# A change to a kernel

A Trainium2 kernel in raw Bass. Each change is traced through the code before it is run; then its result is given, and at the end why.

## The inputs

From the reference program:

~~~python
D_MODEL = 1024
BATCH = 1
SEQ = 1024
DEPTH = 2
HEAD_DIM = 64
ROPE_THETA = 500000.0
ROT_DIM = HEAD_DIM // 4
GRID_W = 64
EPS = 1e-6
NEG_INF = -1e30
QBLK = 128
A_HEADS = 3 * D_MODEL // (4 * HEAD_DIM)
A_WIDTH = A_HEADS * HEAD_DIM
A_PATTERNS = ((128, 1), (512, 4), (2048, 16))
B_GROUP_DIM = 64
B_GROUPS = D_MODEL // (4 * B_GROUP_DIM)
B_WIDTH = B_GROUPS * B_GROUP_DIM
B_CHUNK = 128
EVEN_IN = 3 * A_WIDTH + 2 * B_WIDTH
C_HEADS = D_MODEL // (2 * HEAD_DIM)
C_Q_RANK = D_MODEL // 4
C_KV_RANK = D_MODEL // 8
C_NOPE = HEAD_DIM
C_ROPE = HEAD_DIM // 2
C_V = HEAD_DIM
D_HEADS = D_MODEL // (2 * HEAD_DIM)
D_KV_HEADS = 2
D_GROUP = D_HEADS // D_KV_HEADS
D_THETA = 10000.0
ODD_IN = C_Q_RANK + C_KV_RANK + C_ROPE + (D_HEADS + 2 * D_KV_HEADS) * HEAD_DIM
N_EXPERTS = 16
EC_FACTOR = 2
EXPERT_FF = 512
DEPTH_2 = 1
CTX_LEN = 256
ATTN_WIDTH = D_MODEL // 2
N_Q_HEADS = ATTN_WIDTH // HEAD_DIM
N_KV_HEADS = N_Q_HEADS // 4
Q_PER_KV = N_Q_HEADS // N_KV_HEADS
WINDOW = 128
def setup_inputs(seed=0):
    out = dict(first_inputs(seed))
    for name, value in second_inputs(seed + 1).items():
        if name != "x":
            out[name + "_2"] = value
    return out
def setup_inputs(seed=0):
    import zlib
    import numpy as np
    out = dict(_drawn_inputs(seed))
    spreads = {}
    factors = {'norm_mix': 3.118,
     'even_gmlp_norm': 4.011,
     'even_b_spatial': 4.119,
     'odd_cq_norm': 8.0,
     'odd_ckv_norm': 8.0,
     'odd_dq_norm': 8.0,
     'odd_dk_norm': 8.0,
     'final_norm': 2.789,
     'ctx_2': 4.941,
     'norm1_g_2': 3.662,
     'sink_2': 8.0,
     'decay_w0_2': 3.373,
     'decay_w2_2': 3.79,
     'k_k_2': 64.0,
     'lnx_w_2': 64.0,
     'lnx_b_2': 200.0,
     'norm2_g_2': 8.0}
    for name, (base, spread) in spreads.items():
        noise = np.random.default_rng([zlib.crc32(name.encode()), seed]).standard_normal(out[name].shape)
        drawn = base * np.exp(spread * noise) if base else spread * noise
        out[name] = jnp.asarray(drawn.astype(out[name].dtype))
    for name, factor in factors.items():
        out[name] = (out[name] * factor).astype(out[name].dtype)
    return out
~~~

## The kernel

This version passes the check below. Parts that the changes do not touch are left out, as marked.

~~~python
from contextlib import ExitStack, contextmanager
import numpy as np
import concourse.bass as bass
from concourse import mybir
F32 = mybir.dt.float32
F32R = mybir.dt.float32r
U32 = mybir.dt.uint32
ALU = mybir.AluOpType
ACT = mybir.ActivationFunctionType
AX = mybir.AxisListType
P = 128
D = 1024
S = 1024
TILES = S // P
KT = D // P
# ... lines 16 to 18 left out
BANK = 512
# ... lines 20 to 22 left out
N_EXPERTS, CAP, FF = 16, 128, 512
CTX = 256
LNX_EPS = 1e-5 * 64
RW_CH = 4
T_ALL = CTX + S
CHUNK = 64
PARTS = [(0, 0), (0, 1), (1, 0)]
# ... lines 30 to 43 left out
def stage(nc, *names):
    STAGES[0] += 1
    sems = [nc.alloc_semaphore(f"{n}_s{STAGES[0]}") for n in names]
    with nc.Block(no_gpsimd_drain=True) as block:
        yield (block, *sems)
    nc.clear_and_free_semaphores(sems)
    nc.all_engine_barrier()
class Chip:
    def __init__(self, nc, dram):
        self.nc, self.dram, self.n = nc, dram, 0
        self.psum = nc.alloc_psum_tensor("psum", [P, 8, BANK], F32)
        self.dump = None
    def at(self, name, kb, shape, dt=F32):
        self.n += 1
        nbytes = int(np.prod(shape[1:])) * 4
        assert ARENA + kb * KB + nbytes <= 229344, (name, kb, shape)
        return self.nc.alloc_sbuf_tensor_at(f"{name}_{self.n}", shape, dt, offset=ARENA + int(kb * KB))
def bcast(ap, shape):
    return ap.to_broadcast(shape)
def load(c, pairs, small=False):
    with stage(c.nc, "tables_loaded") as (block, loaded):
        @block.sync
        def _(sp):
            for dst, src in pairs:
                sp.dma_start(dst, src, allow_slow_non_contiguous=small).then_inc(loaded, 16)
            sp.wait_ge(loaded, 16 * len(pairs))
def norm_rows(c, src, dst, tiles, gain, scr):
# ... lines 71 to 74 left out
    with stage(nc, "gain_loaded", "squares_summed", "roots_taken", "rows_scaled", "dve_step") as (
            block, gain_loaded, summed, roots, scaled, dve_step):
        @block.sync
        def _(sp):
            sp.dma_start(gain_b[:], gain.partition_broadcast(P)).then_inc(gain_loaded, 16)
            sp.wait_ge(gain_loaded, 16)
        @block.scalar
        def _(act):
            for t in range(tiles):
                if t >= 2:
                    act.wait_ge(summed, t - 1)
                act.activation(sq[:, t % 2], src[:, t], ACT.Square, accum_out=st[:, 0, t:t + 1]).then_inc(summed, 1)
            act.wait_ge(summed, tiles)
            act.activation(st[:, 1], st[:, 0], ACT.Sqrt, scale=1.0 / D, bias=c.eps[:, 0:1]).then_inc(roots, 1)
        @block.vector
        def _(dve):
# ... lines 91 to 94 left out
            for t in range(tiles):
                dve.scalar_tensor_tensor(dst[:, t], src[:, t], st[:, 2, t:t + 1], gain_b[:],
                                         ALU.mult, ALU.mult).then_inc(scaled, 1)
            dve.wait_ge(scaled, tiles)
def transposes(c, groups):
    nc, ps = c.nc, c.psum
    n = len(groups)
    with stage(nc, "block_transposed", "act_copied", "dve_copied") as (block, done, act_copied, dve_copied):
        @block.tensor
        def _(pe):
            for i, (srcs, dst, _, _) in enumerate(groups):
                if i >= 8:
                    pe.wait_ge(act_copied if i % 2 else dve_copied, (i - 8) // 2 + 1)
                w = dst.shape[0]
                for j, s in enumerate(srcs):
                    last = pe.transpose(ps[0:w, i % 8, j * P:(j + 1) * P], s, c.ident[:])
                last.then_inc(done, 1)
        def copy(i, eng):
            srcs, dst, scale, shift = groups[i]
# ... lines 114 to 120 left out
        def _(act):
            for i in range(1, n, 2):
                src, dst, scale, shift = copy(i, act)
                if scale is None:
                    act.activation(dst, src, ACT.Copy).then_inc(act_copied, 1)
                else:
                    act.activation(dst, src, ACT.Identity, bias=shift, scale=scale).then_inc(act_copied, 1)
        @block.vector
        def _(dve):
            for i in range(0, n, 2):
                src, dst, scale, shift = copy(i, dve)
                if scale is None:
                    dve.tensor_copy(dst, src).then_inc(dve_copied, 1)
                else:
                    dve.tensor_scalar(dst, src, scale, shift, ALU.mult, ALU.add).then_inc(dve_copied, 1)
def rows_to_cols(c, rows, cols, tiles, chunks, col0=0, scale=None, shift=None):
    groups = []
    for half in range(0, tiles, 4):
# ... lines 139 to 145 left out
def cols_in_parts(c, rows, cols, tiles, chunks, turned, scale=None, shift=None):
    ps = c.psum
    groups = [(h, k) for h in range(0, tiles, 4) for k in range(chunks)]
    with stage(c.nc, "block_transposed", "value_ready", "high_ready", "low_ready") as (block, done, value, high, low):
        @block.tensor
        def _(pe):
            for i, (h, k) in enumerate(groups):
                if i >= 8:
                    pe.wait_ge(low if scale is None else value, i - 7)
                for j in range(min(4, tiles - h)):
                    last = pe.transpose(ps[:, i % 8, j * P:(j + 1) * P], rows[:, h + j, k * P:(k + 1) * P],
                                        c.ident[:])
                last.then_inc(done, 1)
# ... lines 159 to 164 left out
        def _(act):
            for i in range(len(groups)):
                k, n, src, hi, _ = place(i)
                act.wait_ge(done, i + 1)
                if scale is not None:
                    if i >= 2:
                        act.wait_ge(low, i - 1)
                    act.activation(src, ps[:, i % 8, 0:n], ACT.Identity, bias=shift[:, k:k + 1],
                                   scale=scale[:, k:k + 1]).then_inc(value, 1)
                    act.wait_ge(value, i + 1)
                act.activation(hi, src, ACT.Copy).then_inc(high, 1)
        @block.vector
        def _(dve):
            for i in range(len(groups)):
                _, _, src, hi, lo = place(i)
                dve.wait_ge(high, i + 1)
                dve.tensor_tensor(lo, src, hi.bitcast(F32), ALU.subtract).then_inc(low, 1)
def linear(c, kt, units, weights, ring, evacuate):
    nc, ps = c.nc, c.psum
    on_act, act_evacuate, dve_evacuate = evacuate
    before = {u: sum(1 for v in range(u) if on_act(v) == on_act(u)) for u in range(len(units))}
# ... lines 186 to 188 left out
    with stage(nc, "unit_summed", "act_evacuated", "dve_evacuated", *names) as (
            block, summed, act_evac, dve_evac, *loaded):
        @block.sync
        def _(sp):
            for w, pairs in enumerate(weights):
                if w >= slots:
                    sp.wait_ge(summed, last_use[w - slots] + 1)
                dst, src = pairs(ring[w % slots])
                sp.dma_start(dst, src).then_inc(loaded[w % slots], 16)
        @block.tensor
        def _(pe):
            for u, (w, operands, shape) in enumerate(units):
                if weights:
                    pe.wait_ge(loaded[w % slots], 16 * (w // slots + 1))
# ... lines 203 to 210 left out
        def _(act):
            for u, (_, _, shape) in enumerate(units):
                if on_act(u):
                    act.wait_ge(summed, u + 1)
                    act_evacuate(u, act, ps[0:shape[0], u % 8, 0:shape[1]]).then_inc(act_evac, 1)
        @block.vector
        def _(dve):
            for u, (_, _, shape) in enumerate(units):
                if not on_act(u):
                    dve.wait_ge(summed, u + 1)
                    dve_evacuate(u, dve, ps[0:shape[0], u % 8, 0:shape[1]]).then_inc(dve_evac, 1)
# ... lines 222 to 226 left out
        weights.append(lambda slot, a=a, b=b: (slot[:, :, 0:b - a], w_rows[:, :, a:b]))
# ... lines 228 to 239 left out
def attention(c, works, scale, tiles_kb, widths, sink=None):
    nc, ps = c.nc, c.psum
    n = len(works)
    biased = works[0][3] is not None
    at = lambda name, off, shape: c.at(name, tiles_kb + off, shape)
# ... lines 245 to 248 left out
    with stage(nc, "scores_ready", "max_ready", "probs_ready", "probs_turned", "act_turned", "dve_turned",
# ... lines 250 to 256 left out
        def _(pe):
            def scores(i):
                q, pieces, _, _, _, _ = works[i]
# ... lines 260 to 265 left out
            def turn(i):
                m = len(works[i][2])
                pe.wait_ge(probs_ready, i + 1)
                if i >= 1:
                    pe.wait_ge(act_turned, i)
# ... lines 271 to 274 left out
                last.then_inc(turned, 1)
            def weigh(i):
                v = works[i][2]
                pe.wait_ge(act_turned, i + 1)
# ... lines 279 to 293 left out
        def _(act):
            def probs(i):
                w = widths(i)
                act.wait_ge(max_ready, i + 1)
                if i >= 2:
                    act.wait_ge(turned, i - 1)
# ... lines 300 to 307 left out
            for i in range(n):
                if i + 1 < n:
                    probs(i + 1)
                act.wait_ge(turned, i + 1)
# ... lines 312 to 314 left out
                act.activation(pt_b[:, i % 2, 0:m, :].rearrange("p a b -> p (a b)"), PT(0)[:, 0:m * P],
                               ACT.Copy).then_inc(act_turned, 1)
        @block.vector
        def _(dve):
# ... lines 319 to 344 left out
            for i in range(n):
# ... lines 346 to 349 left out
                dve.wait_ge(turned, i + 1)
# ... lines 351 to 359 left out
def even_mixer(c, x, w):
    nc, dram = c.nc, c.dram
# ... lines 362 to 377 left out
    with stage(nc, "dve_step") as (block, dve_step):
        @block.vector
        def _(dve):
            step = Step(dve, dve_step)
            cos = c.rope_cos[:, :, 0:8].unsqueeze(2).to_broadcast([P, TILES, 24, 8])
            sin = c.rope_sin[:, :, 0:8].unsqueeze(2).to_broadcast([P, TILES, 24, 8])
            rope(step, dve, heads[:, :, :, 0:8], heads[:, :, :, 8:16], cos, sin, [t[:] for t in tmp])
# ... lines 385 to 388 left out
    ag = c.at("mix_rows", 118, [P, TILES, D])
# ... lines 390 to 411 left out
    ps = c.psum
    with stage(nc, "mixed", "gated") as (block, mixed, gated):
        @block.tensor
        def _(pe):
            for g in range(G):
                pe.matmul(ps[:, g, :].rearrange("p (t e) -> p t e", e=64), wsT[:, g], vv[:, :, g, :],
                          start=True, stop=True).then_inc(mixed, 1)
        @block.vector
        def _(dve):
            for g in range(G):
                dve.wait_ge(mixed, g + 1)
                dve.scalar_tensor_tensor(ag[:, :, A_WIDTH + g * 64:A_WIDTH + (g + 1) * 64],
                                         ps[:, g, :].rearrange("p (t e) -> p t e", e=64), bs[:, g:g + 1],
                                         u[:, :, g * 64:(g + 1) * 64], ALU.add, ALU.mult).then_inc(gated, 1)
# ... lines 426 to 428 left out
def group_norm_rows(c, x, gain, tiles, groups, width, kb):
    sq = c.at("squares", kb, [P, tiles, groups, width])
    st = c.at("stats", kb + tiles * groups * width * 4 / KB, [P, 3, tiles, groups])
    with stage(c.nc, "sums_ready", "roots_ready", "dve_step") as (block, sums, roots, dve_step):
        @block.vector
        def _(dve):
            step = Step(dve, dve_step)
            step(dve.tensor_tensor(sq[:], x, x, ALU.mult))
            dve.tensor_reduce(st[:, 0], sq[:], AX.X, ALU.add).then_inc(sums, 1)
            dve.wait_ge(roots, 1)
            step(dve.reciprocal(st[:, 2], st[:, 1]))
            step(dve.tensor_tensor(x, x, st[:, 2].unsqueeze(3).to_broadcast([P, tiles, groups, width]), ALU.mult))
            step(dve.tensor_tensor(x, x, gain, ALU.mult))
        @block.scalar
        def _(act):
            act.wait_ge(sums, 1)
            act.activation(st[:, 1], st[:, 0], ACT.Sqrt, scale=1.0 / width, bias=c.eps[:, 0:1]).then_inc(roots, 1)
# ... lines 446 to 452 left out
def experts(c, x, layer):
    nc, dram, ps = c.nc, c.dram, c.psum
    hn = c.at("h_rows", 38, [P, TILES, D])
    hT = c.at("h_cols", 70, [P, KT, S])
    norm_rows(c, x, hn, TILES, dram["norm_ffn"][layer], 102)
# ... lines 458 to 465 left out
    gates = c.at("gates", 4.5, [P, N_EXPERTS])
    tokens = c.at("tokens", 4.625, [P, N_EXPERTS], U32)
    h_dram, x_dram = dram["h_scratch"], dram["x_scratch"]
    with stage(nc, "stored", "router_loaded", "logits_ready", "max_off", "exp_ready", "aff_ready", "turned",
               "best_ready", "best_turned", "dve_step") as (
            block, stored, router_loaded, logits_ready, max_off, exp_ready, aff_ready, turned, best_ready,
            best_turned, dve_step):
        @block.sync
        def _(sp):
            sp.dma_start(wr[:], dram["moe_w_router"][layer].rearrange("(k p) e -> p k e", p=P))\
              .then_inc(router_loaded, 16)
            sp.dma_start(h_dram.rearrange("(t p) d -> p t d", p=P), hn[:]).then_inc(stored, 16)
            sp.dma_start(x_dram.rearrange("(t p) d -> p t d", p=P), x[:]).then_inc(stored, 16)
            sp.wait_ge(stored, 32)
        @block.tensor
        def _(pe):
# ... lines 482 to 488 left out
            for t in range(TILES):
                last = pe.transpose(ps[0:16, 1 + t // 4, (t % 4) * P:(t % 4 + 1) * P], lg[:, t], c.ident[:])
            last.then_inc(turned, 1)
            pe.wait_ge(best_ready, 1)
            pe.transpose(ps[:, 3, 0:16], best[:], c.ident[0:16, 0:16])
            pe.transpose(ps[:, 3, 16:32], bestf[:], c.ident[0:16, 0:16]).then_inc(best_turned, 1)
        @block.scalar
        def _(act):
            act.wait_ge(max_off, 1)
            act.activation(lg[:], lg[:], ACT.Exp).then_inc(exp_ready, 1)
        @block.vector
        def _(dve):
            step = Step(dve, dve_step)
            flat = ps[:, 0, 0:128].rearrange("p (t e) -> p t e", e=16)
            wide = lambda a: a.unsqueeze(2).to_broadcast([P, TILES, 16])
            dve.wait_ge(logits_ready, 1)
            step(dve.tensor_reduce(sm[:, 0], flat, AX.X, ALU.max))
            dve.tensor_tensor(lg[:], flat, wide(sm[:, 0]), ALU.subtract).then_inc(max_off, 1)
            dve.wait_ge(exp_ready, 1)
            step(dve.tensor_reduce(sm[:, 0], lg[:], AX.X, ALU.add))
            step(dve.reciprocal(sm[:, 1], sm[:, 0]))
            dve.tensor_tensor(lg[:], lg[:], wide(sm[:, 1]), ALU.mult).then_inc(aff_ready, 1)
            dve.wait_ge(turned, 1)
            step(dve.tensor_copy(aff[:], ps[0:16, 1:3, :].rearrange("p a b -> p (a b)")))
            for r in range(CAP // 8):
                b = best[:, r * 8:(r + 1) * 8]
                step(dve.max(b, aff[:]))
                step(dve.max_index(besti[:, r * 8:(r + 1) * 8], b, aff[:]))
                step(dve.match_replace(aff[:], b, aff[:], -1.0))
            dve.tensor_copy(bestf[:], besti[:]).then_inc(best_ready, 1)
            dve.wait_ge(best_turned, 1)
            step(dve.tensor_copy(gates[:], ps[:, 3, 0:16]), dve.tensor_copy(tokens[:], ps[:, 3, 16:32]))
# ... lines 521 to 552 stand in the diff
                if e >= 2:
                    pool.wait_ge(turned, e - 1)
                pool.indirect_dma_start(xs[:, e % 2], None, h_dram,
                                        bass.IndirectOffsetOnAxis(tokens[:, e:e + 1], 0)).then_inc(pk[e % 2], 16)
            pick(0)
# ... lines 558 to 565 stand in the diff
                                        compute_op=ALU.add).then_inc(scattered, 16)
            pool.wait_ge(scattered, 16 * NE)
        @block.tensor
        def _(pe):
# ... lines 570 to 648 stand in the diff
    hn = c.at("h_rows", 134, [P, TILES, D])
    hT = c.at("h_cols", 38, [P, KT, S])
    norm_rows(c, x, hn, TILES, dram["norm_mix"][1], 180)
    rows_to_cols(c, hn, hT, TILES, KT)
    low = c.at("latent_rows", 118, [P, TILES, 416])
    dqk = c.at("d_rows", 131, [P, TILES, 768])
    dv = c.at("dv_rows", 155, [P, TILES, 128])
    spans = [(0, 416), (416, 928), (928, 1184)]
    def copy_out(s, t, act, p):
        if s == 0:
            return act.activation(low[:, t], p, ACT.Copy)
        if s == 1:
            return act.activation(dqk[:, t, 0:512], p, ACT.Copy)
        act.activation(dqk[:, t, 512:640], p[:, 0:128], ACT.Copy)
        return act.activation(dv[:, t], p[:, 128:256], ACT.Copy)
    linear_rows(c, hT, KT, dram["odd_w_in"][0], spans, 70, 3, TILES, lambda s: True, copy_out, None)
    gains = c.at("norm_gains", 38, [P, 512])
    load(c, [(gains[:, 0:256], dram["odd_cq_norm"][0].partition_broadcast(P)),
             (gains[:, 256:384], dram["odd_ckv_norm"][0].partition_broadcast(P)),
             (gains[:, 384:448], dram["odd_dq_norm"][0].partition_broadcast(P)),
             (gains[:, 448:512], dram["odd_dk_norm"][0].partition_broadcast(P))])
    wide = lambda a, g, w: a.unsqueeze(1).unsqueeze(1).to_broadcast([P, TILES, g, w])
    group_norm_rows(c, low[:, :, 0:256].unsqueeze(2), wide(gains[:, 0:256], 1, 256), TILES, 1, 256, 40)
    group_norm_rows(c, low[:, :, 256:384].unsqueeze(2), wide(gains[:, 256:384], 1, 128), TILES, 1, 128, 40)
# ... lines 673 to 677 left out
    with stage(c.nc, "dve_step") as (block, dve_step):
        @block.vector
        def _(dve):
# ... lines 681 to 684 left out
            kr = low[:, :, 384:416].unsqueeze(2)
# ... lines 686 to 689 left out
    mix = c.at("mix_rows", 175, [P, TILES, D])
# ... lines 691 to 702 left out
    rows_to_cols(c, low, lowT, TILES, 3)
# ... lines 704 to 707 left out
    linear(c, 2, [(0, lambda slot, k, t=t, h=h: (lowT[:, k, t * P:(t + 1) * P], wq[:, k, h * 384:(h + 1) * 384]), (P, 384))
                  for h in range(2) for t in range(TILES)], [], [None],
           (lambda u: True,
            lambda u, act, p: act.activation(q[:, u % 8, (u // 8) * 384:(u // 8 + 1) * 384], p, ACT.Copy), None))
    qr = q[:].rearrange("p t (h e) -> p t h e", e=96)
    tmp = [c.at("rope_tmp", 84 + 4 * i, [P, TILES, 8, 16]) for i in range(4)]
    with stage(c.nc, "dve_step") as (block, dve_step):
        @block.vector
        def _(dve):
            step = Step(dve, dve_step)
            rope(step, dve, qr[:, :, :, 64:80], qr[:, :, :, 80:96], table(c.rope_cos, 8, 24, 8),
                 table(c.rope_sin, 8, 24, 8), [t[:] for t in tmp])
# ... lines 720 to 726 left out
    def split_kv(u, dve, p):
# ... lines 728 to 730 left out
        dve.tensor_copy(kcr[:, t, 4 * h:4 * h + 4, 64:96], low[:, t, 384:416].unsqueeze(1).to_broadcast([P, 4, 32]))
        return dve.tensor_copy(vcr[:, t, 4 * h:4 * h + 4, :], p4[:, :, 64:128])
    linear(c, 1, [(0, lambda slot, k, t=t, h=h: (lowT[:, 2, t * P:(t + 1) * P], wkv[:, h * 512:(h + 1) * 512]), (P, 512))
# ... lines 734 to 744 left out
def second_block(c, x):
    nc, dram, ps = c.nc, c.dram, c.psum
# ... lines 747 to 756 left out
    with stage(nc, "cleared", "loaded", "turned", "copied") as (block, cleared, loaded, turned, copied):
        @block.gpsimd
        def _(pool):
            pool.memset(va[:], 0.0).then_inc(cleared, 1)
            pool.memset(vb[:], 0.0).then_inc(cleared, 1)
        @block.sync
        def _(sp):
            sp.wait_ge(cleared, 2)
            for r, src in rows:
                sp.dma_start(va[r:r + src.shape[0], :], src).then_inc(loaded, 16)
            for tap in range(3):
                cw = dram["conv_w_2"][0, tap]
                sp.dma_start(vb[14 * tap:14 * tap + 12, :], flat(cw[0:1536])).then_inc(loaded, 16)
                sp.dma_start(vb[14 * tap + 12:14 * tap + 13, 0:64], cw[1536:1600].unsqueeze(0)).then_inc(loaded, 16)
                sp.dma_start(vb[14 * tap + 13:14 * tap + 14, 0:96], cw[1600:1696].unsqueeze(0)).then_inc(loaded, 16)
        @block.tensor
        def _(pe):
            pe.wait_ge(loaded, 16 * (len(rows) + 9))
            pe.transpose(ps[:, 0, 0:P], va[:], c.ident[:])
            pe.transpose(ps[:, 1, 0:P], vb[:], c.ident[:]).then_inc(turned, 1)
        @block.vector
        def _(dve):
            dve.wait_ge(turned, 1)
            dve.tensor_copy(conv[:], ps[:, 1, 0:42])
            dve.tensor_copy(vT[:, 0:48], ps[:, 0, 0:48])
            dve.tensor_copy(vT[:, 64:92], ps[:, 0, 64:92]).then_inc(copied, 1)
            dve.wait_ge(copied, 1)
        @block.scalar
        def _(act):
            act.wait_ge(copied, 1)
            act.activation(vT[:, 48:64], ps[:, 0, 48:64], ACT.Silu).then_inc(copied, 1)
            act.wait_ge(copied, 2)
    cond = vT[:, 48:64].rearrange("p (a k) -> p k a", k=KT)
    w_ada = dram["w_ada_2"][0].rearrange("(k p) n -> p k n", p=P)
    ring = [c.at("weights", 38 + 16 * i, [P, KT, BANK]) for i in range(4)]
    linear(c, KT, [(u // 4, lambda slot, k, u=u: (slot[:, k, (u % 4) * P:(u % 4 + 1) * P], cond[:, k]), (P, 2))
                   for u in range(48)],
           [lambda slot, w=w: (slot[:], w_ada[:, :, w * BANK:(w + 1) * BANK]) for w in range(12)], ring,
# ... lines 795 to 800 left out
        def _(dve):
            step = Step(dve, dve_step)
            step(dve.tensor_scalar(mods[:, 0], mod3[:, 1, :, 0], 1.0, None, ALU.add),
                 dve.tensor_scalar(mods[:, 1], mod3[:, 1, :, 1], 1.0, None, ALU.add),
                 dve.tensor_scalar(mods[:, 2], mod3[:, 4, :, 0], 1.0, None, ALU.add))
# ... lines 806 to 838 left out
        def _(sp):
            sp.dma_start(dram["h_scratch"].rearrange("(k p) s -> p k s", p=P), hT[:]).then_inc(stored, 16)
            sp.dma_start(dram["x_scratch"].rearrange("(t p) d -> p t d", p=P), x[:]).then_inc(stored, 16)
            sp.wait_ge(stored, 32)
        @block.vector
        def _(dve):
            step = Step(dve, dve_step)
            rope(step, dve, heads[:, :, 0:10, 0:32], heads[:, :, 0:10, 32:64], table(c.rope_cos),
                 table(c.rope_sin), [t[:] for t in tmp])
            step(dve.tensor_copy(qk[:, :, 640:704], qk[:, :, 576:640]),
                 dve.tensor_copy(qk[:, :, 704:768], qk[:, :, 512:576]))
# ... lines 850 to 858 left out
        def _(dve):
            Step(dve, dve_step)(dve.tensor_scalar(sinks[:, 0], sinks[:, 1], float(HD) ** 0.5, None, ALU.mult))
    works = []
    for h in range(8):
        r, kv = slice(64 * (h % 2), 64 * (h % 2) + 64), h // 4
        kc = 4 if h % 2 == kv else 5
        for t in range(TILES):
            a, b = max(t - 1, 0), min(t + 2, TILES)
            n = (b - a) * P
            first = min(n, 256)
            pieces = [(0, qkT[r, kc, 0:CTX]), (CTX, qkT[r, kc, CTX + a * P:CTX + a * P + first])]
# ... lines 870 to 886 left out
    W = 256
# ... lines 888 to 891 left out
    sg = c.at("gates", 150, [P, 2, 2, W])
# ... lines 893 to 897 left out
    with stage(nc, "weights_loaded_0", "weights_loaded_1", "products_ready", "sigmoids_ready", "branches_gated",
               "merged") as (block, l0, l1, products, sigmoids, gated, merged):
        loaded = (l0, l1)
        @block.sync
        def _(sp):
            for n in range(NW):
# ... lines 904 to 906 left out
                for dst, src in ((wgt[:, n % 2, 0], gates_a), (wgt[:, n % 2, 1], gates_r),
                                 (wbr[:, n % 2, 0], wa), (wbr[:, n % 2, 1], wr)):
                    sp.dma_start(dst, src[:, :, cols]).then_inc(loaded[n % 2], 16)
        @block.tensor
        def _(pe):
            for i in range(NW * TILES):
                n, t = divmod(i, TILES)
                pe.wait_ge(loaded[n % 2], 64 * (n // 2 + 1))
# ... lines 915 to 928 left out
        def _(act):
            for i in range(NW * TILES):
                act.wait_ge(products, i + 1)
                if i >= 2:
                    act.wait_ge(gated, i - 1)
                for j in range(2):
                    act.activation(sg[:, i % 2, j], ps[:, 4 * (i % 2) + j, 0:W], ACT.Sigmoid).then_inc(sigmoids, 1)
# ... lines 936 to 955 left out
            def _(dve):
                dve.tensor_copy(spread[:, j], mod3[:, i, :, 0].unsqueeze(2).to_broadcast([P, KT, P]))\
                   .then_inc(spread_out, 1)
                dve.wait_ge(spread_out, 1)
# ... lines 960 to 979 left out
        def _(dve):
            dve.tensor_copy(g2k[:], g2[:]).then_inc(moved, 1)
            dve.wait_ge(moved, 1)
# ... lines 983 to 989 left out
def mlp(c, x, h, up_raw, down_raw, up, down, hidden, act_tmp, gated, gate):
    nc, dram, ps = c.nc, c.dram, c.psum
    steps = 4 * D // 256
    w_up = dram["w_mlp_up_2"][0].rearrange("(k p) n -> p k n", p=P)
    w_down = dram["w_mlp_down_2"][0].rearrange("(s k p) n -> s p k n", p=P, k=2)
    with stage(nc, "up_loaded_0", "up_loaded_1", "down_loaded_0", "down_loaded_1", "up_high", "up_split",
# ... lines 996 to 1001 left out
        def _(sp):
            for s in range(steps):
                if s >= 2:
                    sp.wait_ge(up_split, s - 1)
                sp.dma_start(up_raw[:, s % 2], w_up[:, :, s * 256:(s + 1) * 256]).then_inc(up_loaded[s % 2], 16)
                if s >= 2:
                    sp.wait_ge(down_split, s - 1)
                sp.dma_start(down_raw[:, s % 2], w_down[s]).then_inc(down_loaded[s % 2], 16)
        @block.tensor
        def _(pe):
            def do_up(s):
                pe.wait_ge(up_split, s + 1)
                for i in range(4):
                    half, f = i // 2, i % 2
# ... lines 1016 to 1023 left out
            def do_down(s):
                pe.wait_ge(down_split, s + 1)
                for i in range(16):
                    u = 16 * s + i
                    t, half = i // 2, i % 2
# ... lines 1029 to 1037 left out
                    last.then_inc(down_done, 1)
# ... lines 1039 to 1044 left out
        def _(act):
            def up_hi(s):
# ... lines 1047 to 1049 left out
                act.activation(up[:, 0], up_raw[:, s % 2], ACT.Copy).then_inc(up_high, 1)
            def down_hi(s):
                act.wait_ge(down_loaded[s % 2], 16 * (s // 2 + 1))
                if s >= 1:
                    act.wait_ge(down_done, 16 * s)
                act.activation(down[:, 0], down_raw[:, s % 2], ACT.Copy).then_inc(down_high, 1)
            def square(s, half):
                for i in (2 * half, 2 * half + 1):
# ... lines 1058 to 1065 left out
                    if s >= 1:
                        act.wait_ge(down_done, 16 * (s - 1) + 8 * (half + 1))
                    act.activation(hidden[:, 0, i % 2, half * 512:(half + 1) * 512], act_tmp[:, 1, i % 2],
                                   ACT.Copy).then_inc(hidden_high, 1)
# ... lines 1070 to 1082 left out
        def _(dve):
# ... lines 1084 to 1098 left out
            def add(s, tiles):
                for i in range(2 * tiles[0], 2 * tiles[-1] + 2):
                    u = 16 * s + i
                    t, cols = i // 2, slice((i % 2) * 512, (i % 2 + 1) * 512)
                    dve.wait_ge(down_done, u + 1)
# ... lines 1104 to 1129 left out
def rwkv(c, hT, hcT, w_in, conv, vT):
    nc, dram, ps = c.nc, c.dram, c.psum
# ... lines 1132 to 1140 left out
    with stage(nc, "weights_loaded_0", "weights_loaded_1", "edges_cleared", "summed", "copied", "convolved",
               "dve_step") as (block, l0, l1, edges, summed, copied, convolved, dve_step):
        loaded = (l0, l1)
        @block.sync
        def _(sp):
            for w, (a, b) in enumerate(cuts):
                if w >= 2:
                    sp.wait_ge(summed, 3 * 4 * (w - 1))
                sp.dma_start(ring[w % 2][:, :, 0:b - a], rw_w[:, :, a:b]).then_inc(loaded[w % 2], 16)
        @block.gpsimd
        def _(pool):
            for col in (0, CTX + 1, T_ALL + 2):
                pool.memset(ub[:, :, col:col + 1], 0.0).then_inc(edges, 1)
        @block.tensor
        def _(pe):
            for j in range(14):
                w = j // 4
                pe.wait_ge(loaded[w % 2], 16 * (w // 2 + 1))
                o = starts[j] - 768 - 512 * w
                for i, (a, b, _) in enumerate(parts):
                    u = 3 * j + i
                    if u >= 6:
                        pe.wait_ge(copied, u - 5)
# ... lines 1164 to 1169 left out
        def _(act):
            for j in range(14):
                if j >= 2:
                    act.wait_ge(convolved, j - 1)
                for i, (a, b, o) in enumerate(parts):
                    u = 3 * j + i
                    act.wait_ge(summed, u + 1)
                    act.activation(ub[0:widths[j], j % 2, o:o + b - a], ps[0:widths[j], u % 6, 0:b - a], ACT.Copy)\
                       .then_inc(copied, 1)
        @block.vector
        def _(dve):
            step = Step(dve, dve_step)
            dve.wait_ge(edges, 3)
            for j in range(14):
                dve.wait_ge(copied, 3 * j + 3)
# ... lines 1185 to 1208 left out
    with stage(nc, "squared", "summed", "rooted", "dve_step", "normalised") as (
            block, squared, summed, rooted, dve_step, normalised):
        pieces = [(j, a, min(a + 512, T_ALL)) for j in range(4) for a in range(0, T_ALL, 512)]
# ... lines 1212 to 1223 left out
        def _(pe):
            pe.wait_ge(squared, 1)
            for i, (j, a, b) in enumerate(pieces):
                if i >= 8:
                    pe.wait_ge(normalised, i - 7)
                pe.matmul(ps[:, i % 8, 0:b - a], blocks[:], sq[:, j, a:b], start=True, stop=True).then_inc(summed, 1)
        @block.scalar
        def _(act):
            act.wait_ge(normalised, len(pieces))
            act.activation(sq[:], sq[:], ACT.Sqrt).then_inc(rooted, 1)
# ... lines 1234 to 1239 left out
    half = c.at("half_biases", 36.625, [P, 16])
# ... lines 1241 to 1251 left out
        (b.lw, b.F, b.e1, b.e2, b.e3, b.rate, b.kd, b.bt, b.kt, b.bb, b.kb, b.rk) = (
            c.at(name, 6 + 14 * g + n, [P, 2, P]) for n, name in enumerate((
                "log_decay", "running_log", "exp_after", "exp_before", "exp_inverse", "rate", "key", "b_scaled",
                "k_scaled", "b_to_end", "k_to_end", "r_times_key")))
# ... lines 1256 to 1274 left out
        def _(act):
            act.activation(rw[0:32, 12, :], rw[0:32, 12, :], ACT.Tanh).then_inc(tanh_done, 1)
            act.wait_ge(tanh_done, 1)
# ... lines 1278 to 1307 left out
        def _(act):
            act.activation(hg, hg, ACT.Sigmoid).then_inc(gate_open, 1)
            act.wait_ge(variance, 1)
            act.activation(st[:, 1], st[:, 0], ACT.Sqrt, scale=1.0 / 64, bias=lneps[:, 0:1]).then_inc(root, 1)
        @block.tensor
        def _(pe):
            pe.wait_ge(gate_open, 1)
            for t in range(TILES):
                pe.matmul(ps[:, t, :], rw[0:96, 13, CTX + t * P:CTX + (t + 1) * P], g2[:], start=True, stop=True)\
                  .then_inc(gates_ready, 1)
# ... lines 1318 to 1340 left out
    for _ in range(lag):
# ... lines 1342 to 1346 left out
def scan(c, d, tiles, m):
    nc, ps = c.nc, c.psum
    (rw, vrow, y, sc, ka, half, rks, mk, keep, m1, m1T, w2, lm, eye, kk, r_, k_, DEC) = (m[n] for n in (
        "rw vrow y sc ka half rks mk keep m1 m1T w2 lm eye kk r_ k_ DEC").split())
# ... lines 1351 to 1358 left out
    slot = lambda par, jj: 2 * par + jj
# ... lines 1360 to 1603 left out
                    dve.tensor_tensor(b.kt[:], b.kd[:], b.e3[:], ALU.mult).then_inc(s["scaled"], 1)
# ... lines 1605 to 1687 left out
    before, after = np.where(k >= q, 0, NEG), np.where(k <= q, 0, NEG)
# ... lines 1689 to 1708 left out
def constants():
# ... lines 1710 to 1712 left out
    half = np.arange(P) // 64
# ... lines 1714 to 1718 left out
def build(nc, dram, out, dump=None, last=None, only=None):
# ... lines 1720 to 1723 left out
    c.ident = c.at("identity", 0, [P, P])
# ... lines 1725 to 1730 left out
        def _(pool):
            pool.memset(c.eps[:], EPS).then_inc(eps_set, 1)
            pool.wait_ge(eps_set, 1)
# ... lines 1734 to 1752 left out
        def _(sp):
            sp.dma_start(out[0].rearrange("(t p) d -> p t d", p=P), rows[:]).then_inc(result_stored, 16)
            sp.wait_ge(result_stored, 16)
# ... lines 1756 to 1759 left out
    arrays, dram = {}, {}
# ... lines 1761 to 1763 left out
        dram[name] = nc.dram_tensor("in_" + name, a.shape, F32, kind="ExternalInput").ap()
    for name in ("h_scratch", "x_scratch"):
        dram[name] = nc.dram_tensor(name, (S, D), F32).ap()
# ... lines 1767 to 1769 left out
~~~

## The check

Each version is built for the chip and then run in the instruction-level simulator with its race detector on. The run must end, and the outputs must be finite and agree with the reference within bounds. A version can fail by a data race, a semaphore race, a deadlock, NaN or inf, wrong values, a read of memory that it has not written, or a refusal by the build. The simulator fills memory that was never written with NaN and refuses most reads of bytes that still belong to an earlier tile.

## Change 1, to the kernel above

~~~diff
--- before.py
+++ after.py
@@ -521,32 +521,43 @@
     if c.dump:
         c.dump("gates", gates)
     NE = N_EXPERTS
-    wg = c.at("w_gate", 38, [P, 2, KT, FF])
-    wu = c.at("w_up", 70, [P, 2, KT, FF])
-    wd = c.at("w_down", 102, [P, 2, 4, D])
-    xs = c.at("picked", 134, [P, 2, D])
-    xT = c.at("picked_cols", 142, [P, 2, KT, P])
-    sg = c.at("silu_gate", 150, [P, 2, FF])
-    ac = c.at("activated", 154, [P, 2, FF])
-    aT = c.at("activated_cols", 158, [P, 2, 4, P])
-    y = c.at("expert_out", 162, [P, 2, D])
-    with stage(nc, "gate_up_loaded_0", "gate_up_loaded_1", "down_loaded_0", "down_loaded_1", "picked_0", "picked_1",
-               "picked_turned", "picked_copied", "gate_up_done", "silu_done", "activated", "act_turned",
-               "act_copied", "down_done", "scaled_dve", "scattered", "scaled_act") as (
-            block, gu0, gu1, dn0, dn1, pk0, pk1, turned, copied, gate_up, silu, activated, aturned, acopied, down,
-            scaled, scattered, scaled_act):
-        gu, dn, pk = (gu0, gu1), (dn0, dn1), (pk0, pk1)
+    RAW_SLOTS, PART_SLOTS = 6, 5
+    raw = c.at("weights_raw", 38, [P, RAW_SLOTS, 4, BANK])
+    part = c.at("weight_parts", 38 + 8 * RAW_SLOTS, [P, PART_SLOTS, 2, 4, BANK], F32R)
+    kb = 38 + 8 * RAW_SLOTS + 16 * PART_SLOTS
+    xs = c.at("picked", kb, [P, 2, D])
+    xT = c.at("picked_parts", kb + 8, [P, 2, KT, P], F32R)
+    sg = c.at("silu_gate", kb + 16, [P, FF])
+    ac = c.at("activated", kb + 18, [P, FF])
+    aT = c.at("activated_parts", kb + 20, [P, 2, 4, P], F32R)
+    y = c.at("expert_out", kb + 24, [P, 2, D])
+    pieces = []
+    for e in range(NE + 1):
+        if e < NE:
+            pieces += [("gate", e, 0), ("gate", e, 1), ("up", e, 0), ("up", e, 1)]
+        if e >= 1:
+            pieces += [("down", e - 1, 0), ("down", e - 1, 1)]
+    at_piece = {q: n for n, q in enumerate(pieces)}
+    AHEAD = PART_SLOTS - 1
+    def source(kind, e, h):
+        if kind == "down":
+            return dram["moe_w_down"][layer, e].rearrange("(h k p) n -> h p k n", p=P, k=2)[h]
+        return dram["moe_w_" + kind][layer, e].rearrange("(h k p) f -> h p k f", p=P, k=4)[h]
+    with stage(nc, "picked_0", "picked_1", "picked_turned", "picked_high", "picked_low", "high_ready", "low_ready",
+               "piece_used", "silu_done", "activated", "act_turned", "act_high", "act_low", "scaled", "scattered",
+               *[f"piece_loaded_{i}" for i in range(RAW_SLOTS)]) as (
+            block, pk0, pk1, turned, picked_high, picked_low, high, low, used, silu, activated, aturned, act_high,
+            act_low, scaled, scattered, *loaded):
+        pk = (pk0, pk1)
         @block.sync
         def _(sp):
-            for e in range(NE):
-                b = e % 2
-                if e >= 2:
-                    sp.wait_ge(gate_up, e - 1)
-                sp.dma_start(wg[:, b], dram["moe_w_gate"][layer, e].rearrange("(k p) f -> p k f", p=P)).then_inc(gu[b], 16)
-                sp.dma_start(wu[:, b], dram["moe_w_up"][layer, e].rearrange("(k p) f -> p k f", p=P)).then_inc(gu[b], 16)
-                if e >= 2:
-                    sp.wait_ge(down, e - 1)
-                sp.dma_start(wd[:, b], dram["moe_w_down"][layer, e].rearrange("(k p) f -> p k f", p=P)).then_inc(dn[b], 16)
+            for n, q in enumerate(pieces):
+                if n >= RAW_SLOTS:
+                    sp.wait_ge(low, n - RAW_SLOTS + 1)
+                slot = raw[:, n % RAW_SLOTS]
+                if q[0] == "down":
+                    slot = slot.rearrange("p (k g) f -> p k (g f)", g=2)
+                sp.dma_start(slot, source(*q)).then_inc(loaded[n % RAW_SLOTS], 16)
         @block.gpsimd
         def _(pool):
             def pick(e):
@@ -558,8 +569,7 @@
             for e in range(NE):
                 if e + 1 < NE:
                     pick(e + 1)
-                pool.wait_ge(scaled, e + 1)
-                pool.wait_ge(scaled_act, e + 1)
+                pool.wait_ge(scaled, 2 * e + 2)
                 if e >= 1:
                     pool.wait_ge(scattered, 16 * e)
                 pool.indirect_dma_start(x_dram, bass.IndirectOffsetOnAxis(tokens[:, e:e + 1], 0), y[:, e % 2], None,
@@ -570,79 +580,114 @@
             def turn(e):
                 pe.wait_ge(pk[e % 2], 16 * (e // 2 + 1))
                 if e >= 1:
-                    pe.wait_ge(copied, 2 * e)
+                    pe.wait_ge(picked_low, 2 * e)
                 for k in range(KT):
                     last = pe.transpose(ps[:, k // 4, (k % 4) * P:(k % 4 + 1) * P], xs[:, e % 2, k * P:(k + 1) * P],
                                         c.ident[:])
                 last.then_inc(turned, 1)
             turn(0)
-            for e in range(NE):
-                b = e % 2
-                pe.wait_ge(copied, 2 * e + 2)
-                pe.wait_ge(gu[b], 32 * (e // 2 + 1))
-                if e >= 1:
-                    pe.wait_ge(activated, e)
-                for bank, wt in ((2, wg), (3, wu)):
-                    for k in range(KT):
-                        last = pe.matmul(ps[:, bank, :], xT[:, b, k], wt[:, b, k], start=(k == 0), stop=(k == KT - 1))
-                last.then_inc(gate_up, 1)
-                if e + 1 < NE:
+            for n, (kind, e, h) in enumerate(pieces):
+                w = part[:, n % PART_SLOTS]
+                if h == 0 and kind == "gate":
+                    pe.wait_ge(picked_low, 2 * e + 2)
+                    if e >= 1:
+                        pe.wait_ge(activated, e)
+                if h == 0 and kind == "down":
+                    pe.wait_ge(act_low, e + 1)
+                    if e >= 1:
+                        pe.wait_ge(scaled, 2 * e)
+                pe.wait_ge(low, n + 1)
+                for m, (a, b) in enumerate(PARTS):
+                    first, final = h == 0 and m == 0, h == 1 and m == 2
+                    if kind == "down":
+                        for half in range(2):
+                            for k in range(2):
+                                last = pe.matmul(ps[:, 5 + half, :], aT[:, a, 2 * h + k], w[:, b, 2 * k + half],
+                                                 start=(first and k == 0), stop=(final and k == 1))
+                    else:
+                        for k in range(4):
+                            last = pe.matmul(ps[:, 2 if kind == "gate" else 3, :], xT[:, a, 4 * h + k], w[:, b, k],
+                                             start=(first and k == 0), stop=(final and k == 3))
+                last.then_inc(used, 1)
+                if (kind, h) == ("up", 1) and e + 1 < NE:
                     turn(e + 1)
-                pe.wait_ge(activated, e + 1)
-                if e >= 1:
-                    pe.wait_ge(acopied, e)
-                for k in range(4):
-                    last = pe.transpose(ps[:, 4, k * P:(k + 1) * P], ac[:, b, k * P:(k + 1) * P], c.ident[:])
-                last.then_inc(aturned, 1)
-                pe.wait_ge(acopied, e + 1)
-                pe.wait_ge(dn[b], 16 * (e // 2 + 1))
-                if e >= 1:
-                    pe.wait_ge(scaled, e)
-                    pe.wait_ge(scaled_act, e)
-                for half in range(2):
+                e_act = 0 if (kind, e, h) == ("up", 0, 1) else e + 1 if (kind, h) == ("down", 1) and e + 1 < NE else None
+                if e_act is not None:
+                    pe.wait_ge(activated, e_act + 1)
+                    if e_act >= 1:
+                        pe.wait_ge(act_low, e_act)
                     for k in range(4):
-                        last = pe.matmul(ps[:, 5 + half, :], aT[:, b, k], wd[:, b, k, half * 512:(half + 1) * 512],
-                                         start=(k == 0), stop=(k == 3))
-                last.then_inc(down, 1)
+                        last = pe.transpose(ps[:, 4, k * P:(k + 1) * P], ac[:, k * P:(k + 1) * P], c.ident[:])
+                    last.then_inc(aturned, 1)
+        def behind(n, gate_up_done, down_done):
+            if 0 <= n - AHEAD < len(pieces):
+                kind, e, h = pieces[n - AHEAD]
+                if (kind, h) == ("up", 1):
+                    gate_up_done(e)
+                    if e == 0:
+                        down_done(-1)
+                if (kind, h) == ("down", 1):
+                    down_done(e)
         @block.scalar
         def _(act):
-            for e in range(NE):
-                b = e % 2
-                act.wait_ge(gate_up, e + 1)
-                if e >= 2:
-                    act.wait_ge(activated, e - 1)
-                act.activation(sg[:, b], ps[:, 2, :], ACT.Silu).then_inc(silu, 1)
-                act.wait_ge(down, e + 1)
-                if e >= 2:
-                    act.wait_ge(scattered, 16 * (e - 1))
-                act.activation(y[:, b, 512:1024], ps[:, 6, :], ACT.Copy, scale=gates[:, e:e + 1])\
-                   .then_inc(scaled_act, 1)
-        @block.vector
-        def _(dve):
-            def copy_rows(e):
-                dve.wait_ge(turned, e + 1)
-                if e >= 2:
-                    dve.wait_ge(gate_up, e - 1)
+            def gate_up_done(e):
+                act.wait_ge(used, at_piece["up", e, 1] + 1)
+                if e >= 1:
+                    act.wait_ge(activated, e)
+                act.activation(sg[:], ps[:, 2, :], ACT.Silu).then_inc(silu, 1)
+                if e + 1 < NE:
+                    picked_hi(e + 1)
+            def picked_hi(e):
+                act.wait_ge(turned, e + 1)
                 for h in range(2):
-                    dve.tensor_copy(xT[:, e % 2, 4 * h:4 * h + 4].rearrange("p a b -> p (a b)"), ps[:, h, :])\
-                       .then_inc(copied, 1)
-            copy_rows(0)
-            for e in range(NE):
-                b = e % 2
+                    act.activation(xT[:, 0, 4 * h:4 * h + 4].rearrange("p a b -> p (a b)"), ps[:, h, :], ACT.Copy)\
+                       .then_inc(picked_high, 1)
+            def down_done(e):
+                if e + 1 < NE:
+                    act.wait_ge(aturned, e + 2)
+                    act.activation(aT[:, 0].rearrange("p a b -> p (a b)"), ps[:, 4, :], ACT.Copy)\
+                       .then_inc(act_high, 1)
+                if e >= 0:
+                    act.wait_ge(used, at_piece["down", e, 1] + 1)
+                    if e >= 2:
+                        act.wait_ge(scattered, 16 * (e - 1))
+                    for half in range(2):
+                        act.activation(y[:, e % 2, half * 512:(half + 1) * 512], ps[:, 5 + half, :], ACT.Copy,
+                                       scale=gates[:, e:e + 1]).then_inc(scaled, 1)
+            picked_hi(0)
+            for n in range(len(pieces) + AHEAD):
+                if n < len(pieces):
+                    act.wait_ge(loaded[n % RAW_SLOTS], 16 * (n // RAW_SLOTS + 1))
+                    if n >= PART_SLOTS:
+                        act.wait_ge(used, n - PART_SLOTS + 1)
+                    act.activation(part[:, n % PART_SLOTS, 0], raw[:, n % RAW_SLOTS], ACT.Copy).then_inc(high, 1)
+                behind(n, gate_up_done, down_done)
+        @block.vector
+        def _(dve):
+            def gate_up_done(e):
                 dve.wait_ge(silu, e + 1)
-                if e >= 2:
-                    dve.wait_ge(aturned, e - 1)
-                dve.tensor_tensor(ac[:, b], sg[:, b], ps[:, 3, :], ALU.mult).then_inc(activated, 1)
+                if e >= 1:
+                    dve.wait_ge(aturned, e)
+                dve.tensor_tensor(ac[:], sg[:], ps[:, 3, :], ALU.mult).then_inc(activated, 1)
                 if e + 1 < NE:
-                    copy_rows(e + 1)
-                dve.wait_ge(aturned, e + 1)
-                if e >= 2:
-                    dve.wait_ge(down, e - 1)
-                dve.tensor_copy(aT[:, b].rearrange("p a b -> p (a b)"), ps[:, 4, :]).then_inc(acopied, 1)
-                dve.wait_ge(down, e + 1)
-                if e >= 2:
-                    dve.wait_ge(scattered, 16 * (e - 1))
-                dve.tensor_scalar(y[:, b, 0:512], ps[:, 5, :], gates[:, e:e + 1], None, ALU.mult).then_inc(scaled, 1)
+                    picked_lo(e + 1)
+            def picked_lo(e):
+                for h in range(2):
+                    dve.wait_ge(picked_high, 2 * e + h + 1)
+                    lo, hi = (xT[:, i, 4 * h:4 * h + 4].rearrange("p a b -> p (a b)") for i in (1, 0))
+                    dve.tensor_tensor(lo, ps[:, h, :], hi.bitcast(F32), ALU.subtract).then_inc(picked_low, 1)
+            def down_done(e):
+                if e + 1 < NE:
+                    dve.wait_ge(act_high, e + 2)
+                    lo, hi = (aT[:, i].rearrange("p a b -> p (a b)") for i in (1, 0))
+                    dve.tensor_tensor(lo, ps[:, 4, :], hi.bitcast(F32), ALU.subtract).then_inc(act_low, 1)
+            picked_lo(0)
+            for n in range(len(pieces) + AHEAD):
+                if n < len(pieces):
+                    dve.wait_ge(high, n + 1)
+                    dve.tensor_tensor(part[:, n % PART_SLOTS, 1], raw[:, n % RAW_SLOTS],
+                                      part[:, n % PART_SLOTS, 0].bitcast(F32), ALU.subtract).then_inc(low, 1)
+                behind(n, gate_up_done, down_done)
     load(c, [(x[:], x_dram.rearrange("(t p) d -> p t d", p=P))])
 def odd_mixer(c, x):
     dram = c.dram
~~~

### Trace

1. Hunks in order.
 - Buffers: `raw` (6 slots), `part` (5 slots, F32R), `xs`, `xT` and `aT` in parts, single `sg` and `ac`, double `y`.
 - Piece list, `AHEAD = 4`, `source`, and new semaphores `high`, `low`, `used`, `picked_high/low`, `act_high/low`, `scaled` and `loaded[6]`.
 - sync: one DMA per piece, gated on `low`.
 - gpsimd: the scatter wait becomes `scaled, 2 * e + 2`; `pick` and its place in the loop are unchanged.
 - tensor: runs over pieces; banks 0-1 hold the turn, 2/3 gate/up, 4 the activated turn, 5/6 down.
 - scalar and vector: split the pieces and run the `behind` callbacks four pieces late.

2. Space. `raw` is 6\*4\*512\*4 = 49152 bytes (48 KB), from 38 to 86. `part` is 5\*2\*4\*512\*4 = 81920 bytes (80 KB), from 86 to 166. Then `xs` 166-174, `xT` 174-182, `sg` 182-184, `ac` 184-186, `aT` 186-190, `y` 190-198. The top is 198 KB. The passing code puts `mix_rows` at 175 with 32 KB, reaching 207 KB through the same assertion, so 198 fits whatever ARENA is. No two of the new buffers overlap. `gates` and `tokens` lie at 4.5 and 4.625 KB, below them.

3. Shapes. A gate piece from `source` is [128, 4, 512], which equals `raw[:, slot]`. A down piece is [128, 2, 1024], and the slot is viewed as `p k (g f)` with k=2 and g\*f=1024. Down matmul: `w[:, b, 2 * k + half]` is row block k, columns half\*512, against `aT[:, a, 2 * h + k]`; row (2h+k)\*128+p agrees with `(h k p)`. Gate uses 4h+k against the same layout with k=4. Contractions match.

4. PSUM groups. For gate, start is true only at h=0, m=0, k=0, and stop at h=1, m=2, k=3, all in bank 2; up does the same in bank 3. For down, each half has its own bank, 5 or 6, and its start falls at k=0 of m=0, h=0. Does any other group open in those banks meanwhile? Turns use banks 0, 1 and 4, so no `first_mm` clears another group's bits. Both matmul operands are F32R and the output is F32.

5. Raw ring. DMA n≥6 waits `low, n - 5`. At n=6 that is low≥1: the vector engine has finished reading slot 0, and it began only after `high`≥1, which follows the scalar read. `loaded[0]` then goes from 16 to 32, and the first 16 was already consumed before the second DMA was issued. No mixed counts.

6. Part ring. Scalar at n=5 waits `used`≥1 before it writes slot 0. Vector writes the low half after `high`≥6. PE reads piece n after `low`≥n+1. Each hand-over has a completion increment on the producing instruction. This ring is ordered.

7. Does the four-piece lag stall at the start? Scalar n=4 needs no `used`; n=5, 6 and 7 need `used`≥1, 2 and 3. PE runs pieces 0-3 with `low`≥1..4 and `picked_low`≥2. The latter comes from `picked_hi(0)` and `picked_lo(0)`, which stand before both loops, and from turn(0) with `pk0`≥16 from pick(0). At n=7, scalar runs `gate_up_done(0)` with `used`≥4, then Silu, then `picked_hi(1)` waiting `turned`≥2. PE after piece 3 (up,0,1) runs turn(1): `pk1`≥16 from pick(1), and `picked_low`≥2, both met. Vector sees `silu`≥1, increments `activated` to 1, and runs `picked_lo(1)`. PE's e_act=0 branch waits `activated`≥1, then `aturned`=1. Scalar `down_done(-1)` waits `aturned`≥1, sets `act_high`=1; vector sets `act_low`=1. The first expert gets through its gate and up pieces, its activation and the transposes of it.

8. PSUM sharing in those steps. Banks 0/1: scalar copies each half, and vector reads half h only after `picked_high`≥2e+h+1. Bank 4: vector reads after `act_high`≥1, and the next transposes wait `act_low`. Bank 2 is rewritten for e=1 after `activated`≥1, and `activated` follows `silu`. Scalar's read of bank 1 may run beside vector's read of bank 0, which are different banks. No collision arises here.

9. Next trip on PE. Pieces for e=1 are 4 (gate,1,0), 5 (gate,1,1), 6 (up,1,0), 7 (up,1,1), and after them 8 (down,0,0) and 9 (down,0,1). Piece 4 waits `picked_low`≥4 and `activated`≥1, both met by step 7. Pieces 4-7 run with `low` up to 8; vector completed `low` 8 at its n=7 before its callbacks.

10. After piece 7, `(kind, h) == ("up", 1) and e + 1 < NE` calls turn(2). It waits `pe.wait_ge(pk[e % 2], 16 * (e // 2 + 1))`, that is `pk0`≥32. Who provides the second 16? Only pick(2). On gpsimd the order is pick(0); at e=0 pick(1), `pool.wait_ge(scaled, 2)`, scatter(0); at e=1 pick(2). So pick(2) is behind `scaled`≥2.

11. Who raises `scaled` to 2? Only scalar's `down_done(0)`, which waits `used, at_piece["down", 0, 1] + 1` = 10. `used` stands at 8 after piece 7, and pieces 8 and 9 follow turn(2) on PE's in-order stream. The loop closes: PE waits for `pk0`=32, gpsimd for `scaled`=2, scalar for `used`=10, PE again. `down_done(-1)` skips the `scaled` part because of `if e >= 0`, so it supplies nothing. pick's own wait, `turned`≥1, is met and does not matter here.

12. Was this present before? The removed loop ran the down product of expert 0 before the gate/up of expert 1 and turn(2), so `scaled` could arrive. Moving down(e-1) behind up(e) while gpsimd kept its order creates the cycle.

13. The other engines: scalar goes on to n=11, `gate_up_done(1)`, where `used`≥8 is met. It raises `silu` to 2, then waits in `picked_hi(2)` for `turned`≥3, which turn(2) never gives. sync halts once `low` stops rising. Nothing escapes the cycle, and no timing changes it.

14. Weighing: space, shapes, rings and PSUM hand-overs close up to the stall, and no race or illegal operand shows in the printed lines. The circular wait is certain on every schedule, in the first layer's second expert. The forecast is a run that hangs in the experts stage.

Verdict before the run: it deadlocks (chance of passing: 3 in 100).

### Result

The version deadlocked.

~~~text
DeadlockException: Deadlock detected!
simulate(): machine quiescent with 16 timeline(s) still parked — deadlock:
  Core 0: ACT waits for PE, PE waits for PL, PL waits for ACT.
  Core 0: ACT is stuck at I-8634 (Activation, kernel.
~~~

## Trying a fix

Steps 10 and 11 found it: "PE waits for PL" is `turn(2)` on `pk0`, "PL waits for ACT" is `scaled`, "ACT waits for PE" is `turned` in `picked_hi(2)`, as in step 13. The repair must issue `pick(e + 2)` before scatter e's wait.

~~~diff
--- before.py
+++ after.py
@@ -567,7 +567,8 @@
                                         bass.IndirectOffsetOnAxis(tokens[:, e:e + 1], 0)).then_inc(pk[e % 2], 16)
             pick(0)
+            pick(1)
             for e in range(NE):
-                if e + 1 < NE:
-                    pick(e + 1)
+                if e + 2 < NE:
+                    pick(e + 2)
                 pool.wait_ge(scaled, 2 * e + 2)
                 if e >= 1:
~~~

`pick(e + 2)` now waits only for `turned` at e + 1 and for scatters through e - 1, whose down products precede up(e + 1). The same `turned` wait protects the two `xs` slots and the `pk` counts, and no space is added. At the tail, piece 94 waits for `act_low` 16, raised at n = 97, which needs only `used` 94. A semaphore or data race after the former stall remains the main risk. Chance of passing: 88 in 100.

The patched version passed the check.

The run confirms that the deadlock is gone; the patched version was not run on a chip. The patch cures the fault and keeps the pipelining.

"The repair must issue" is too strong: by the counts, `turn(e + 1)` could instead move behind down(e - 1) and the transposes that follow it, with `picked_hi(e + 1)` and `picked_lo(e + 1)` at the end of `down_done(e - 1)`. The transposes must stay ahead, because `down_done` waits for `aturned` before it raises `scaled`. This order was not run.

"needs only `used` 94" is false: `act_low` 16 needs `aturned` 16, which PE raises with the transposes behind piece 93, and ACT's wait for `used` 94 stands after the copy that raises `act_high` to 16. pick(e + 2) needs scatter e - 1 only issued.

## Why change 1 failed

The deciding rule comes from the code: an in-order stream cannot reach an instruction behind a wait that this instruction must itself help to satisfy. Before the change, PE's order, the down product of expert 0 ahead of turn(2), kept Pool's order harmless.

Not run on a chip, but the same counts can never be met there; the Trainium skill page "Debugging Trainium Hangs" lists unsatisfiable semaphore waits as a cause of hangs.

The trace in hindsight. The trace's forecast of a deadlock was right, and steps 10 and 11 decided it. One part of step 11 is false as a picture of the stall: "scalar for `used`=10". ACT never reaches that wait; it is parked at `turned`≥3, as step 13 then states. Step 12 rightly names the old protection. The pass of the patched version bears out the space, ring and PSUM closures of steps 2 to 8 for the simulator only.

To carry over. When one engine's loop is software-pipelined so that a product moves behind the next item's work, recount for each item, from the first to the last, every prefetch that another in-order queue issues after waiting on that product.
